# A change to a kernel

A Trainium2 kernel in raw Bass. Each change is traced through the code before it is run; then its result is given, and at the end why.

## The inputs

From the reference program:

~~~python
D_MODEL = 1024
BATCH = 1
SEQ = 512
DEPTH = 2
GRID_W = 64
CTX_LEN = 256
N_MIXERS = 2
N_MLA = (DEPTH + 1) // 2
N_HYENA = DEPTH // 2
MLA_HEADS = 16
QK_NOPE = 64
QK_ROPE = 32
QK_DIM = QK_NOPE + QK_ROPE
V_HEAD = 64
Q_LORA = 512
KV_LORA = 256
ROPE_THETA = 10000.0
Q_BLOCK = 128
HY_BANDS = 16
HY_POS_DIM = 1 + 2 * HY_BANDS
HY_FILTER_HIDDEN = 64
HY_DECAY_SLOW = math.log(100.0) / 1.5
HY_DECAY_FAST = math.log(100.0) / 0.3
HY_FILTER_INIT = 0.02
D_FF = 2816
EPS = 1e-6
F32 = jnp.float32
DEPTH_2 = 1
SSM_WIDTH = D_MODEL // 2
SSM_GROUP_SIZE = 16
SSM_GROUPS = SSM_WIDTH // SSM_GROUP_SIZE
SSM_STATE = 64
DT_MIN = 1e-3
DT_MAX = 1e-1
POOL_WIDTH = D_MODEL // 2
POOL_WINDOWS = (2, 4, 8, 16)
POOL_GROUPS = len(POOL_WINDOWS)
POOL_GROUP = POOL_WIDTH // POOL_GROUPS
N_IN = 2 * SSM_WIDTH + 2 * POOL_WIDTH + 2 * D_MODEL
_drawn_inputs = setup_inputs
def setup_inputs(seed=0):
    out = dict(first_inputs(seed))
    for name, value in second_inputs(seed + 1).items():
        if name != "x":
            out[name + "_2"] = value
    return out
def setup_inputs(seed=0):
    import zlib
    import numpy as np
    out = dict(_drawn_inputs(seed))
    spreads = {}
    factors = {'mla_g_q': 8.0,
     'hy_b_out': 8.0,
     'ffn_conv_b': 2.734,
     'b_in_2': 7.982,
     'ssm_log_dt_2': 45.384,
     'ssm_lam_re_2': 64.0,
     'ssm_lam_im_2': 38.432,
     'ssm_b_re_2': 54.736,
     'ssm_b_im_2': 58.968,
     'ssm_c_re_2': 56.36,
     'ssm_c_im_2': 55.88,
     'ssm_b_glu_2': 54.767}
    for name, (base, spread) in spreads.items():
        noise = np.random.default_rng([zlib.crc32(name.encode()), seed]).standard_normal(out[name].shape)
        drawn = base * np.exp(spread * noise) if base else spread * noise
        out[name] = jnp.asarray(drawn.astype(out[name].dtype))
    for name, factor in factors.items():
        out[name] = (out[name] * factor).astype(out[name].dtype)
    return out
~~~

## The kernel

This version passes the check below. Parts that the changes do not touch are left out, as marked.

~~~python
import math
from contextlib import ExitStack, contextmanager
import numpy as np
import concourse.bass as bass
from concourse import mybir
F32 = mybir.dt.float32
F32R = mybir.dt.float32r
ALU = mybir.AluOpType
ACT = mybir.ActivationFunctionType
AX = mybir.AxisListType
ds = bass.ds
P = 128
D = 1024
L = 512
LC = 256
LK = L + LC
KD = D // P
HEADS = 16
NOPE, ROPE, VH = 64, 32, 64
QL, KVL = 512, 256
DFF = 2816
KF = DFF // P
NUP = 2 * KF
GROUPS, GC, ST = 32, 16, 64
# ... lines 25 to 31 stand in the diff
HID_F = 64
ROUND = 1.5 * 2.0 ** 23
TWO_PI = 2.0 * math.pi
PI_A = 6.28125
PI_B = 1.93500518798828125e-3
PI_C = TWO_PI - PI_A - PI_B
LN2_A = 0.693359375
LN2_B = math.log(2.0) - LN2_A
# ... lines 40 to 49 left out
PARAMS = [("modb", 96), ("gmix", 16), ("gffn", 16), ("gq", 4), ("gkv", 2), ("hbin", 24), ("hcw", 72),
          ("hcb", 24), ("hdb", 8), ("hbo", 8), ("fcw", 2 * 3 * NUP), ("fcb", 2 * NUP), ("gfin", 8),
          ("g2", 8), ("bin2", 32), ("sd", 4), ("bglu", 4), ("pscale", 4), ("gfin2", 8),
          ("logdt", NM), ("lre", NM), ("lim", NM), ("tcol", 4), ("invc", 64)]
# ... lines 54 to 76 left out
def build(nc, a):
    with ExitStack() as ctx:
# ... lines 79 to 81 left out
        def place(name, shape, dt, at=None):
# ... lines 83 to 88 left out
        def sem(name):
            return ctx.enter_context(nc.semaphore(name))
# ... lines 91 to 99 left out
        SC = place("SC", [P, 128], F32)
# ... lines 101 to 106 left out
        IDENT = place("IDENT", [P, P], F32)
        H2T = place("H2T", [P, L], F32)
        SL = place("SL", [P, 4, NM], F32)
        PW = place("PW", [P, 2, 4, NM], F32)
        big = where[0]
        class Region:
            def __init__(self, at=None):
                self.at = big if at is None else at
            def put(self, name, shape, dt=F32):
                t = place(name, shape, dt, at=self.at)
                self.at = (self.at + 4 * int(np.prod(shape[1:])) + 31) // 32 * 32
                return t
# ... lines 119 to 132 left out
        MX = [Region(r.at - 4 * 8 * L - 4 * 4 * LK + 4 * D * i).put(f"MX{i}", [P, D]) for i in range(3)]
# ... lines 134 to 143 left out
        cc_at = r.at
        CCB = r.put("CCB", [P, D])
        CK32 = Region(cc_at).put("CK32", [P, 2, LK])
        XSQ = Region(hc_at).put("XSQ", [P, KD, L])
        r = Region()
# ... lines 149 to 151 left out
        SSQA = r.put("SSQA", [P, LK])
        RTA = r.put("RTA", [P, LK])
        K1 = r.put("K1", [P, L])
        r = Region(pt_at + 4 * 6 * L)
# ... lines 156 to 161 left out
        r = Region()
        hidh_at, hidl_at = r.at, r.at + 4 * KF * L
        HIDH = r.put("HIDH", [P, KF, L], F32R)
        HIDL = r.put("HIDL", [P, KF, L], F32R)
        ZA = r.put("ZA", [P, L])
        ZG = r.put("ZG", [P, L])
        HID = r.put("HID", [P, L])
        t_at = r.at
        SSQ = r.put("SSQ", [P, L])
        RT = r.put("RT", [P, L])
        TN = [r.put(f"TN{i}", [P, L]) for i in range(2)]
# ... lines 173 to 195 stand in the diff
        TV = r.put("TV", [P, NC5])
        PHA, PHB = ZA, ZG
        r = Region()
        VP = r.put("VP", [P, KD, L])
        X1 = r.put("X1", [P, KD, L])
        pq_at = r.at
# ... lines 202 to 210 left out
        r = Region(pq_at)
# ... lines 212 to 215 left out
        r = Region(hl_at)
        G = r.put("G", [P, 8, L])
        r = Region(top)
# ... lines 219 to 221 left out
        r = Region()
        UA = r.put("UA", [P, 4, L])
        ZAB = r.put("ZAB", [P, 8, L])
        cb_at = r.at
# ... lines 226 to 229 left out
        GAB = r.put("GAB", [P, 16, L])
        PAD = 16
        ub_at = r.at
        UB = r.put("UB", [P, 4, PAD + L])
# ... lines 234 to 248 left out
        w_at = r.at
# ... lines 250 to 252 left out
        r = Region(t_at)
        YAH = r.put("YAH", [P, 4, L], F32R)
        YAL = r.put("YAL", [P, 4, L], F32R)
        PBUF = [Region(w_at + 4096 * i).put(f"PBUF{i}", [P, PAD + L]) for i in range(2)]
        HBG = SC[:, 120:124]
        HB = SC[:, 104:120]
        r = Region()
        MH = r.put("MH", [P, KD, L], F32R)
        ML = r.put("ML", [P, KD, L], F32R)
        d_bt = nc.dram_tensor("s5_bt", (P, 2 * T5, 4 * P), F32).ap()
        d_bb = nc.dram_tensor("s5_bb", (P, 2, NM * 2 * GC), F32).ap()
        d_cb = nc.dram_tensor("s5_cb", (P, 2, T5 * NM * 2 * GC), F32).ap()
        d_kb = nc.dram_tensor("s5_kb", (P, 4 * T5 * P), F32).ap()
        d_cs = nc.dram_tensor("s5_cs", (P, 2, NM * NC5), F32).ap()
# ... lines 267 to 269 left out
        def par(name, k=0, n=1):
            return PAR[:, COL[name] + k:COL[name] + k + n]
        def par_at(name, k):
            return PAR[:, ds(k + COL[name], 1)]
        tile_loaded = [sem(f"tile_loaded{i}") for i in range(2)]
        tile_hi = sem("tile_hi")
        tile_split = sem("tile_split")
        tile_done = sem("tile_done")
        names = """par_in x_in ctx_in c_in cc_in first_in0 first_in1 first_in2 first_in3 mod_in0 mod_in1 tab_in
# ... lines 279 to 286 stand in the diff
        BY_POOL = (0, 2, 4, 6, 8, 10, 12, 13)
        FROM_ONE = "pt s_tr pv hid ml".split()
        NORMS = ["x0", "ctx", "cq", "ckx", "ckc", "ffn0", "hy", "ffn1", "fin", "n2", "fin2"]
        NTILES = dict(x0=8, ctx=8, cq=4, ckx=2, ckc=2, ffn0=8, hy=8, ffn1=8, fin=0, n2=8, fin2=0)
        NINDEX = {n: k for k, n in enumerate(NORMS)}
        NBASE, _n = {}, 0
# ... lines 293 to 295 left out
        GAIN = dict(x0=lambda k: (AB[:, 0, k:k + 1], AB[:, 1, k:k + 1]),
                    ctx=lambda k: (AB[:, 2, k:k + 1], AB[:, 3, k:k + 1]),
                    cq=lambda k: (par("gq", k), None), ckx=lambda k: (par("gkv", k), None),
                    ckc=lambda k: (par("gkv", k), None))
        for n in ("ffn0", "hy", "ffn1"):
            GAIN[n] = GAIN["x0"]
        GAIN["n2"] = lambda k: (par("g2", k), None)
# ... lines 303 to 309 left out
        def mod(layer, part, k=0, n=KD):
            at = 48 * layer + KD * part + k
            return MOD[:, at:at + n]
# ... lines 313 to 342 left out
        def pe_hyena(pe, linear, first_two, stat, mm3, chunk):
            def taps(c, n):
                pe.wait_ge(S["h2c"], n + 1)
# ... lines 346 to 419 left out
            pe.wait_ge(S["ylo"], 8)
# ... lines 421 to 425 left out
        def act_hyena(act, norm, squares, load_table):
            def window(n, c, tt, i=0):
                act.wait_ge(S["tap_read"], n)
                act.activation(WN[:, :], ADEC[:, 512 * c:512 * c + 512], ACT.Exp,
                               scale=par_at("tcol", tt)).then_inc(S["window"], 1)
                act.wait_ge(S["pq"], n + 1)
                act.copy(PH[:, ds(tt, 1), :].rearrange("p a n -> p (a n)"), TP[:, :]).then_inc(S["pqh"], 1)
                act.copy(QH[:, ds(tt, 1), :].rearrange("p a n -> p (a n)"), TF[:, :]).then_inc(S["pqh"], 1)
# ... lines 434 to 441 left out
            def values_hi(c, tt):
                act.wait_ge(S["tv"], 4 * c + tt + 1)
                act.copy(UTH[:, tt, :], bank(6 + tt % 2)).then_inc(S["uth"], 1)
# ... lines 445 to 463 left out
            def spectrum_copies(c):
                for f in range(4):
# ... lines 466 to 470 left out
                    for part in range(2):
                        act.copy(DT[part][:, :], bank(4 * ((f + 1) % 2) + 2 + part)).then_inc(S["hcopy"], 1)
            def y_hi(n):
                act.wait_ge(S["iev"], n + 1)
                act.copy(HH[:, n, :], X1[:, n, :]).then_inc(S["yhi"], 1)
# ... lines 476 to 490 left out
        def dve_hyena(dve, norm, link, own, columns, sums_ready, add_squares):
            def filter_time(n, tt):
                if not (isinstance(n, int) and n == 0):
                    dve.wait_ge(S["tapmm"], n)
                dve.tensor_copy(H2C[:, :], H2T[:, ds(tt * P, P)]).then_inc(S["h2c"], 1)
            def taps(n, tt, first):
# ... lines 497 to 504 left out
                dve.tensor_tensor(TF[:, :], TF[:, :], TG[:, :], ALU.subtract).then_inc(S["pq"], 1)
                at = (slice(None), ds(tt, 1), slice(None))
# ... lines 507 to 586 left out
            for n in range(8):
                dve.wait_ge(S["yhi"], n + 1)
                dve.tensor_tensor(HL[:, n, :], X1[:, n, :], HH[:, n, :].bitcast(F32), ALU.subtract
                                  ).then_inc(S["ylo"], 1)
# ... lines 591 to 599 left out
        def s5(k):
            return S5[:, k, :] if k >= 0 else SL[:, k + 4, :]
        (MG45, FT5, FH5, FL5, Z5, AN5, K5, R5, SN5, HS5, E5, NR5, NI5, DEN5, CR5, CI5, TMP5, DT5, MAG5
         ) = range(-4, 15)
        def row_half(g):
            return slice(ST * g, ST * g + ST)
        def dve_setup(dve, link, reduce_angle):
            def tt(out, x, y, op):
                link(dve.tensor_tensor(out, x, y, op))
            def exp(x, out, less_one=None):
                k, r, q, two_k = s5(K5), s5(R5), s5(TMP5), s5(CR5)
                link(dve.tensor_scalar(r, x, 88.72, -88.03, ALU.min, ALU.max))
                link(dve.tensor_scalar(k, r, 1.0 / math.log(2.0), ROUND, ALU.mult, ALU.add))
                link(dve.tensor_scalar(k, k, ROUND, None, ALU.subtract))
                for part in (LN2_A, LN2_B):
                    link(dve.scalar_tensor_tensor(r, k, -part, r, ALU.mult, ALU.add))
                link(dve.tensor_scalar(q, r, 1.0 / math.factorial(8), None, ALU.mult))
                for n in range(7, 0, -1):
                    link(dve.scalar_tensor_tensor(q, q, 1.0 / math.factorial(n), r, ALU.add, ALU.mult))
                link(dve.tensor_scalar(two_k.bitcast(mybir.dt.int32), k, 127.0, 2.0 ** 23, ALU.add, ALU.mult))
                tt(q, q, two_k, ALU.mult)
                tt(out, q, two_k, ALU.add)
                if less_one is not None:
                    link(dve.scalar_tensor_tensor(less_one, two_k, -1.0, q, ALU.add, ALU.add))
# ... lines 624 to 631 left out
            def coefficients():
                dve.wait_ge(S["s5a"], 2)
                tt(s5(HS5), s5(HS5), s5(HS5), ALU.mult)
                link(dve.tensor_scalar(s5(HS5), s5(HS5), 2.0, None, ALU.mult))
                link(dve.scalar_tensor_tensor(s5(NR5), s5(E5), 1.0, s5(HS5), ALU.add, ALU.mult))
                tt(s5(NR5), s5(E5), s5(NR5), ALU.subtract)
                tt(s5(NI5), s5(MAG5), s5(SN5), ALU.mult)
                tt(s5(DEN5), par("lre", 0, NM), par("lre", 0, NM), ALU.mult)
                tt(s5(TMP5), par("lim", 0, NM), par("lim", 0, NM), ALU.mult)
                tt(s5(DEN5), s5(DEN5), s5(TMP5), ALU.add)
                link(dve.reciprocal(s5(DEN5), s5(DEN5)))
                for out, p, q, op in ((CR5, NR5, NI5, ALU.add), (CI5, NI5, NR5, ALU.subtract)):
                    tt(s5(out), s5(p), par("lre", 0, NM), ALU.mult)
                    tt(s5(TMP5), s5(q), par("lim", 0, NM), ALU.mult)
                    tt(s5(out), s5(out), s5(TMP5), op)
                    tt(s5(out), s5(out), s5(DEN5), ALU.mult)
            def pw(part, q):
                return PW[:, part, q - 1, :]
            def square_of(out, q):
                tt(s5(TMP5), pw(1, q), pw(1, q), ALU.mult)
                tt(pw(0, out), pw(0, q), pw(0, q), ALU.mult)
                tt(pw(0, out), pw(0, out), s5(TMP5), ALU.subtract)
                link(dve.scalar_tensor_tensor(pw(1, out), pw(0, q), 2.0, pw(1, q), ALU.mult, ALU.mult))
            def powers():
                link(dve.tensor_scalar(pw(0, 1), s5(NR5), 1.0, None, ALU.add))
                link(dve.tensor_copy(pw(1, 1), s5(NI5)))
                square_of(2, 1)
                tt(s5(TMP5), pw(1, 2), pw(1, 1), ALU.mult)
                tt(pw(0, 3), pw(0, 2), pw(0, 1), ALU.mult)
                tt(pw(0, 3), pw(0, 3), s5(TMP5), ALU.subtract)
                tt(s5(TMP5), pw(1, 2), pw(0, 1), ALU.mult)
                tt(pw(1, 3), pw(0, 2), pw(1, 1), ALU.mult)
                tt(pw(1, 3), pw(1, 3), s5(TMP5), ALU.add)
# ... lines 665 to 752 stand in the diff
                                             PS[r, 2, :].rearrange("p (a c) -> p a c", c=2 * GC)))
                    for i in range(4):
                        dve.scalar_tensor_tensor(KLAG[:, i, 0, :], IDENT[:, :], par("sd", i), KLAG[:, i, 0, :],
                                                 ALU.mult, ALU.add).then_inc(S["klag"], 1)
            def quarter(k, c):
                v = SL[:, k + 4, :].rearrange("p (h i m) -> p h m i", h=2, i=2)
                m = 2 * (c % 2)
                return v[:, c // 2, m:m + 2, :].unsqueeze(3).to_broadcast([P, 2, 2, NC5])
            def phases(c):
                t = TV[:, :].unsqueeze(1).unsqueeze(1).to_broadcast([P, 2, 2, NC5])
                pa, pb = [T[:, :].rearrange("p (m i k) -> p m i k", m=2, i=2) for T in (PHA, PHB)]
                if c == 0:
                    dve.wait_ge(S["tv_in"], 16)
                tt(pb, quarter(FT5, c), t, ALU.mult)
                tt(pa, quarter(FH5, c), t, ALU.mult)
                link(dve.tensor_scalar(PHB[:, :], PHB[:, :], ROUND, ROUND, ALU.add, ALU.subtract))
                tt(PHA[:, :], PHA[:, :], PHB[:, :], ALU.subtract)
                tt(pb, quarter(FL5, c), t, ALU.mult)
                dve.tensor_tensor(PHA[:, :], PHA[:, :], PHB[:, :], ALU.add).then_inc(S["ph"], 1)
            def sine(c):
                dve.wait_ge(S["wv"], 4 * c + 4)
# ... lines 774 to 790 stand in the diff
                    act.copy(STG[k][:, :], bank(2 + k)).then_inc(S["bt_ev"], 1)
# ... lines 792 to 807 stand in the diff
                act.wait_ge(S[f"tab_out{c % 2}"], 32)
            act.activation(s[:, :], PHA[:, :], ACT.Sin, scale=math.pi).then_inc(S["wv"], 1)
            act.wait_ge(S["wv"], 4 * c + 2)
            act.activation(PHA[:, :], PHB[:, :], ACT.Sin, bias=SC[:, 6:7], scale=-math.pi).then_inc(S["wv"], 1)
            act.activation(co[:, :], PHB[:, :], ACT.Sin, bias=SC[:, 6:7], scale=-TWO_PI).then_inc(S["wv"], 1)
        def tables_out(act, c):
            act.wait_ge(S["wv"], 4 * c + 4)
            act.dma_start(d_cs[:, 0, 512 * c:512 * c + 512], COW[c % 2][:, :]).then_inc(S[f"tab_out{c % 2}"], 16)
# ... lines 816 to 822 stand in the diff
                    pe.wait_ge(S["bt_ev"], c - 3)
                for i in range(4):
                    m = pe.transpose(PS[:, 2 + n, i * P:(i + 1) * P],
                                     BBD[:, c % 2, c // 2, 4 * i:4 * i + 4, :].rearrange("p m c -> p (m c)"),
# ... lines 827 to 839 stand in the diff
            for j in range(4):
                ring("in2a", a["win2a"], j)
            sp.wait_ge(tile_done, FIRST_TILE["in2a"])
            sp.wait_ge(S["bt_out"], 16 * 2 * T5)
            sp.dma_start(BT[:, :, :, :].rearrange("p c i n -> p c (i n)"), d_bt).then_inc(S["bt_in"], 16)
            sp.wait_ge(S["tab_out0"], 64)
            sp.wait_ge(S["tab_out1"], 64)
            sp.dma_start(CS[:, :, :], d_cs).then_inc(S["cs_in"], 16)
            ring("in2a", a["win2a"], 4)
            ring("in2a", a["win2a"], 5)
            sp.wait_ge(S["klag_out"], 16)
            sp.dma_start(KB2[:, :, :, :].rearrange("p i q c -> p (i q c)"), d_kb).then_inc(S["kb_in"], 16)
            ring("in2a", a["win2a"], 6)
            sp.wait_ge(S["cbd_out"], 32)
            sp.dma_start(CB2[:, :, :, :, :].rearrange("p r q m c -> p r (q m c)"), d_cb).then_inc(S["cb_in"], 16)
            ring("in2a", a["win2a"], 7)
            for st, w in (("zab", "wzab"), ("ga", "wga")):
                with sp.Fori(0, 4) as i:
# ... lines 858 to 873 left out
        def pe_second(pe, linear, first_two, stat, mm3, chunk):
# ... lines 875 to 882 left out
            def drive(hh):
                pe.wait_ge(S["p2ev"], 2 * hh + 2)
                if hh:
                    pe.wait_ge(S["burd"], hh)
                else:
                    pe.wait_ge(S["bt_in"], 16)
# ... lines 889 to 898 left out
            def read_out(hh):
                if hh:
                    pe.wait_ge(S["gel"], 2 * hh)
                else:
                    pe.wait_ge(S["kb_in"], 16)
                    pe.wait_ge(S["cb_in"], 16)
# ... lines 905 to 916 left out
            def fill(stage, j, f):
                pe.wait_ge(S["p2ev"], f - 1)
# ... lines 919 to 938 left out
            pe.wait_ge(S["pll"], 4)
# ... lines 940 to 977 left out
        def act_second(act, norm, squares, load_table):
            act.wait_ge(S["stat"], NINDEX["fin"] + 1)
            act.activation(RT[:, :], bank(7), ACT.Sqrt, bias=SC[:, 0:1], scale=1.0 / D).then_inc(S["sqrt"], 1)
# ... lines 981 to 984 left out
            def fill(f, stage, j):
                act.wait_ge(tile_done, FIRST_TILE[stage] + j + 1)
                src = bank(f % 2)
                if f < 4:
                    ins = act.activation(UA[:, f, :], src, ACT.Identity, bias=par("bin2", f), scale=1.0)
                elif f < 8:
                    ins = act.activation(UB[:, f - 4, PAD:PAD + L], src, ACT.Identity, bias=par("bin2", f + 4), scale=1.0)
                elif f < 16:
                    ins = act.activation(ZAB[:, f - 8, :], src, ACT.Silu,
                                         bias=par("bin2", f - 4 if f < 12 else f), scale=1.0)
                else:
                    ins = act.activation(GAB[:, f - 16, :], src, ACT.Tanh, bias=HB[:, f - 16:f - 15], scale=0.5)
                ins.then_inc(S["p2ev"], 1)
            def pooled_hi(g):
                act.wait_ge(S["pool"], g + 1)
                act.copy(PLH[:, g, :], TY[g % 2][:, :]).then_inc(S["plh"], 1)
# ... lines 1001 to 1012 left out
            for j in range(8):
# ... lines 1014 to 1016 left out
                if j == 4:
                    ssm_out(1)
                    for k in range(4):
                        act.wait_ge(S["gel"], k + 1)
                        act.copy(YH[:, k, :], UA[:, k, :]).then_inc(S["yh"], 1)
            for g in range(4):
                act.wait_ge(S["ybf"], g + 1)
                act.copy(PLH[:, g, :], TY[g % 2][:, :]).then_inc(S["ybh"], 1)
            for j in range(4):
                act.wait_ge(tile_done, FIRST_TILE["glu"] + j + 1)
                act.activation(TS[j][:, :], bank(GLU_BANK[j]), ACT.Tanh, bias=HBG[:, j:j + 1],
                               scale=0.5).then_inc(S["sg"], 1)
            for j in range(4):
# ... lines 1030 to 1033 left out
                act.copy(YAH[:, j, :], TS[j][:, :]).then_inc(S["yah"], 1)
# ... lines 1035 to 1046 left out
            act.activation(RT[:, :], bank(7), ACT.Sqrt, bias=SC[:, 0:1], scale=1.0 / D).then_inc(S["sqrt"], 1)
        def dve_second(dve, norm, link, own, reduce_angle, add_squares, sums_ready):
            def tt(out, x, y, op):
                link(dve.tensor_tensor(out, x, y, op))
# ... lines 1051 to 1062 left out
            dve.tensor_copy(SC[:, 10:11], ONES[:, 0:1]).then_inc(S["radd"], 1)
# ... lines 1064 to 1069 left out
            def rotate(hh):
                dve.wait_ge(S["bmm"], hh + 1)
                if hh == 0:
                    dve.wait_ge(S["cs_in"], 16)
# ... lines 1074 to 1084 left out
            def scan(hh):
                for w in (WA, WB):
                    for mm in range(4):
                        for i2 in range(2):
                            m = 4 * (2 * hh + i2) + mm
                            ins = dve.tensor_tensor_scan(w[:, mm, i2, :], SL[:, 0, m:m + 1].to_broadcast([P, NC5]),
                                                         w[:, mm, i2, :], 0.0, ALU.mult, ALU.add)
                    link(ins)
            def states(hh):
# ... lines 1094 to 1102 left out
                dve.tensor_tensor(sre, sre, sim, ALU.subtract).then_inc(S["prd"], 1)
# ... lines 1104 to 1107 left out
            def pooled(g):
                win = 2 << g
                dve.wait_ge(S["p2ev"], 4 + g + 1)
# ... lines 1111 to 1117 left out
                if g >= 2:
                    dve.wait_ge(S["pll"], g - 1)
                link(dve.scalar_tensor_tensor(out[:, :], src[:, PAD:PAD + L], 1.0 / win, u, ALU.mult, ALU.subtract))
                tt(out[:, 0:win], src[:, PAD:PAD + win], par("invc", 16 * g, win), ALU.mult)
                dve.tensor_tensor(out[:, 0:win], out[:, 0:win], u[:, 0:win], ALU.subtract).then_inc(S["pool"], 1)
            def pooled_lo(g):
                dve.wait_ge(S["plh"], g + 1)
                dve.tensor_tensor(PLL[:, g, :], TY[g % 2][:, :], PLH[:, g, :].bitcast(F32), ALU.subtract
                                  ).then_inc(S["pll"], 1)
# ... lines 1127 to 1144 left out
            def lo(out, src, hi, sem):
                dve.tensor_tensor(out, src, hi.bitcast(F32), ALU.subtract).then_inc(sem, 1)
# ... lines 1147 to 1156 left out
            dve.wait_ge(S["p2ev"], 16)
# ... lines 1158 to 1177 left out
            dve.wait_ge(S["p2ev"], 32)
# ... lines 1179 to 1211 left out
        block = ctx.enter_context(nc.Block())
        @block.sync
        def _(sp):
# ... lines 1215 to 1239 left out
            sp.dma_start(PAR[:, :], a["par"]).then_inc(S["par_in"], 16)
# ... lines 1241 to 1278 left out
        def _(pool):
            pool.memset(ONES[:, :], 1.0).then_inc(S["pchain"], 1)
            pool.memset(SC[:, 0:1], EPS).then_inc(S["pchain"], 1)
            pool.memset(IDENT[:, :], 0.0).then_inc(S["pchain"], 1)
            for k, name in enumerate(FROM_ONE):
                pool.memset(SC[:, 32 + k:33 + k], 0.0).then_inc(S[name], 1)
# ... lines 1285 to 1287 left out
            def split(stage, j, i=0, per=0):
# ... lines 1289 to 1299 left out
                pool.tensor_tensor(WL[s][:, 0:n], RAW[s][:, 0:n], WH[s][:, 0:n].bitcast(F32),
                                   ALU.subtract).then_inc(tile_split, 1)
# ... lines 1302 to 1342 left out
        def _(pe):
# ... lines 1344 to 1356 left out
            def linear(stage, j, xh, xl, evac, i=0, per=0, kn=KD, tiles=1, hidden=None, heads=False, ready=None):
# ... lines 1358 to 1360 left out
                for h in range(tiles):
                    t = FIRST_TILE[stage] + j * tiles + h
                    pe.wait_ge(tile_split, i * (per * tiles) + (t + 1))
                    for k in range(kn):
                        kk = h * kn + k
                        if hidden is not None:
                            pe.wait_ge(S["hidl"], hidden + kk + 1)
# ... lines 1368 to 1515 left out
            with pe.Fori(0, 3) as i:
# ... lines 1517 to 1522 left out
            with pe.Fori(0, 3) as i:
                for j in range(2):
                    linear("wo", 2 + j, HH, HL, (S["resid"], 0), i, 2)
            for l in range(2):
                if l == 1:
                    pe_hyena(pe, linear, first_two, stat, mm3, chunk)
                stat(f"ffn{l}", SSQ)
                first_two(f"up{l}", f"ffn{l}")
                def up_pair(n, i=0, per=0):
# ... lines 1532 to 1551 stand in the diff
                           hidden=KF * l if j == 0 else None)
                with pe.Fori(0, 3) as i:
                    for j in range(2):
                        linear(f"down{l}", 2 + j, HIDH, HIDL, (S["resid"], RBASE[f"down{l}"]), i, 2, kn=11, tiles=2)
            pe_second(pe, linear, first_two, stat, mm3, chunk)
        @block.scalar
        def _(act):
# ... lines 1559 to 1565 left out
            def root(name, w, dn, rt):
# ... lines 1567 to 1569 left out
                act.activation(rt[:, 0:w], bank(7, w), ACT.Sqrt, bias=SC[:, 0:1], scale=1.0 / dn
                               ).then_inc(S["sqrt"], 1)
            def norm(name, dst, w, dn, rt, tn, tm, shift=0):
                if name != "x0":
                    root(name, w, dn, rt)
                for k in range(NTILES[name]):
# ... lines 1576 to 1580 left out
                    if bias is None:
                        act.copy(out, src).then_inc(S["nh"], 1)
                    else:
                        act.activation(out, src, ACT.Identity, bias=bias, scale=1.0).then_inc(S["nh"], 1)
# ... lines 1585 to 1612 left out
            for j in range(4):
# ... lines 1614 to 1616 left out
                act.copy(C32[:, j, :], bank((OBASE["dq"] + j) % 2)).then_inc(S["cq_ev"], 1)
# ... lines 1618 to 1621 left out
            for j in range(2):
                b = OBASE["kv"] + 2 * j
                act.wait_ge(S["kv_x"], j + 1)
                act.copy(CK32[:, j, 0:L], bank(b % 2)).then_inc(S["ckv_ev"], 1)
                act.wait_ge(tile_done, FIRST_TILE["kv"] + j + 1)
                act.copy(CK32[:, j, L:LK], bank((b + 1) % 2, LC)).then_inc(S["ckv_ev"], 1)
# ... lines 1628 to 1656 left out
            def turn_copy(h, kt, i=0, per=0):
# ... lines 1658 to 1660 left out
                act.copy(PT[:, kt, :], bank(6 + kt % 2)).then_inc(S["pt"], 1)
# ... lines 1662 to 1692 left out
            def ffn_up(l, i, o=0):
                n = KF * l + o
                t = FIRST_TILE[f"up{l}"] + 2 * o
                for half, buf in ((0, ZA), (1, ZG)):
                    act.wait_ge(tile_done, i * 2 + (t + half + 1))
                    if half == 0:
                        act.wait_ge(S["hid"], i + n + 1)
                    c = KF * half + l * NUP + o
                    act.activation(buf[:, :], bank((OBASE[f"up{l}"] + half) % 2), ACT.Identity,
                                   scale=par_at("fcw", i + (l * 3 * NUP + NUP + KF * half + o)),
                                   bias=par_at("fcb", i + c)).then_inc(S["za"], 1)
                    if half == 0:
                        if l == 0 and o < LAST0:
                            act_drives(act, o)
                        if l == 1 and o < LAST1:
                            act_reads(act, o)
                act.wait_ge(S["zc"], i * 2 + (2 * n + 2))
                act.activation(ZG[:, :], ZG[:, :], ACT.Silu).then_inc(S["silu"], 1)
                act.wait_ge(S["hid"], i + (n + 1) + 1)
                act.copy(HIDH[:, ds(i + o, 1), :].rearrange("p a n -> p (a n)"), HID[:, :]
                         ).then_inc(S["hidh"], 1)
# ... lines 1714 to 1716 left out
            with act.Fori(0, 3) as i:
                for j in range(2):
                    squares("wo", 2 + j, i, 2)
            for l in range(2):
                if l == 1:
                    act_hyena(act, norm, squares, load_table)
                act.wait_ge(S["ab"], 2 if l == 0 else 4)
                norm(f"ffn{l}", HH, L, D, RT, TN, TM)
                load_table(ACT.Silu)
                if l == 0:
# ... lines 1727 to 1735 stand in the diff
                            squares("down0", j, i, 2)
                    continue
                act.dma_start(SCC[:, :, :, :], a["s5bc"][:, 2:4]).then_inc(S["s5c_in"], 16)
                act.dma_start(TV[:, :], a["tvec"]).then_inc(S["tv_in"], 16)
                act.wait_ge(S["bb_out"], 16)
# ... lines 1741 to 1747 stand in the diff
                    squares("down1", j)
                    if 1 <= j < 5:
                        tables_out(act, j - 1)
                    if j < 4:
                        waves(act, j)
                    if j == 4:
                        load_table(ACT.Sqrt)
            act_second(act, norm, squares, load_table)
        @block.vector
        def _(dve):
            own = Tally(S["dchain"])
            def link(ins):
                v = own.up()
                ins.then_inc(S["dchain"], 1)
                dve.wait_ge(S["dchain"], v)
# ... lines 1763 to 1765 left out
            def norm(name, src, dst_h, dst_l, w, rt, tn, tm, shift=0):
                if name != "x0":
                    inverse(name, w, rt)
                def low(k):
# ... lines 1770 to 1774 left out
                    if bias is None:
                        ins = dve.tensor_tensor(dst_l[:, k, shift:shift + w], t, hi, ALU.subtract)
                    else:
                        ins = dve.scalar_tensor_tensor(dst_l[:, k, shift:shift + w], t, bias, hi, ALU.add,
                                                       ALU.subtract)
                    ins.then_inc(S["nl"], 1)
# ... lines 1781 to 1804 left out
            for j in range(16):
# ... lines 1806 to 1808 left out
                ins = dve.tensor_tensor_reduce(C32[:, 2 * (j % 2):2 * (j % 2) + 2, :].rearrange("p a n -> p (a n)"),
# ... lines 1810 to 1813 left out
                if j in BY_POOL:
                    ins.then_inc(S["mod_used"], 1)
# ... lines 1816 to 1827 left out
            dve.tensor_copy(SC[:, 2:3], ONES[:, 0:1]).then_inc(S["ab"], 1)
# ... lines 1829 to 1831 left out
            for j in range(4):
                dve.wait_ge(S["cq_sq"], j + 1)
                if j == 0:
                    ins = dve.tensor_copy(SSQA[:, 0:L], MX[0][:, 0:L])
                else:
                    dve.wait_ge(S["cq_add"], j)
                    ins = dve.tensor_tensor(SSQA[:, 0:L], SSQA[:, 0:L], MX[j % 2][:, 0:L], ALU.add)
                ins.then_inc(S["cq_add"] if j < 3 else S["ssq"], 1)
# ... lines 1840 to 1845 left out
            dve.tensor_copy(SC[:, 3:4], ONES[:, 0:1]).then_inc(S["ssq"], 1)
# ... lines 1847 to 1860 left out
            dve.tensor_copy(SC[:, 4:5], ONES[:, 0:1]).then_inc(S["ssq"], 1)
# ... lines 1862 to 1890 left out
            def out_lo(h, i=0, per=0):
                v = slice(VH * (h % 2), VH * (h % 2) + VH)
                at = (v, ds(i * (per // 2) + h // 2, 1), slice(None))
                dve.wait_ge(S["ohi"], i * per + (h + 1))
                dve.tensor_tensor(HL[at].rearrange("p a n -> p (a n)"), PS[v, 4 + h % 2, :],
                                  HH[at].rearrange("p a n -> p (a n)").bitcast(F32),
                                  ALU.subtract).then_inc(S["olo"], 1)
# ... lines 1898 to 1956 left out
            def conv_side(buf, bk, w0, w2, z, zwait, i):
                dve.wait_ge(S["za"], zwait)
                link(dve.scalar_tensor_tensor(buf[:, 1:L], bank(bk)[:, 0:L - 1], w0, buf[:, 1:L],
                                              ALU.mult, ALU.add))
                dve.scalar_tensor_tensor(buf[:, 0:L - 1], bank(bk)[:, 1:L], w2, buf[:, 0:L - 1],
                                         ALU.mult, ALU.add).then_inc(S["zc"], 1)
            prepare_drives, prepare_reads, phases, sine = dve_setup(dve, link, reduce_angle)
            def ffn_up(l, i, o=0):
                n = KF * l + o
                for half, buf in ((0, ZA), (1, ZG)):
                    c = l * 3 * NUP + KF * half + o
                    conv_side(buf, (OBASE[f"up{l}"] + half) % 2, par_at("fcw", i + c),
                              par_at("fcw", i + (c + 2 * NUP)), None, i * 2 + (2 * n + half + 1), i)
                    if half == 0:
                        if l == 0 and o < LAST0:
                            prepare_drives(o)
                        if l == 1 and o < LAST1:
                            prepare_reads(o)
                dve.wait_ge(S["silu"], i + (n + 1))
                dve.wait_ge(S["zc"], i * 2 + (2 * n + 2))
                dve.tensor_tensor(HID[:, :], ZG[:, :], ZA[:, :], ALU.mult).then_inc(S["hid"], 1)
                dve.wait_ge(S["hidh"], i + (n + 1))
                dve.tensor_tensor(HIDL[:, ds(i + o, 1), :].rearrange("p a n -> p (a n)"), HID[:, :],
                                  HIDH[:, ds(i + o, 1), :].rearrange("p a n -> p (a n)").bitcast(F32),
                                  ALU.subtract).then_inc(S["hidl"], 1)
# ... lines 1982 to 1986 left out
            def sums_ready():
                dve.tensor_copy(SC[:, 3:4], ONES[:, 0:1]).then_inc(S["ssq"], 1)
# ... lines 1989 to 1997 left out
            for l in range(2):
# ... lines 1999 to 2005 left out
                if l == 0:
                    dve.wait_ge(S["bt_mm"], 2 * T5)
                    dve.wait_ge(S["bb_out"], 16)
                else:
                    dve.wait_ge(S["kmm"], 1)
                    dve.wait_ge(S["cbd_out"], 32)
# ... lines 2012 to 2029 left out
def constants():
# ... lines 2031 to 2043 left out
    sign = np.repeat([-1.0, 1.0, -1.0, 1.0], q)[:, None]
# ... lines 2045 to 2048 left out
    tt, ff = np.arange(L), np.arange(L)
# ... lines 2050 to 2066 left out
def lay_out(x):
# ... lines 2068 to 2110 left out
    packed = dict(
# ... lines 2112 to 2116 left out
        logdt=cols(np.repeat(x["ssm_log_dt_2"].reshape(GROUPS, 1), ST, axis=1)), lre=cols(x["ssm_lam_re_2"]),
# ... lines 2118 to 2131 left out
~~~

## The check

Each version is built for the chip and then run in the instruction-level simulator with its race detector on. The run must end, and the outputs must be finite and agree with the reference within bounds. A version can fail by a data race, a semaphore race, a deadlock, NaN or inf, wrong values, a read of memory that it has not written, or a refusal by the build. The simulator fills memory that was never written with NaN and refuses most reads of bytes that still belong to an earlier tile.

## Change 1, to the kernel above

~~~diff
--- before.py
+++ after.py
@@ -25,7 +25,7 @@
 NM = GROUPS * ST // P
 T5 = 4
 NC5 = L // T5
-LAST0, LAST1 = 13, 12
+LAST0, LAST1 = 14, 14
 EPS = 1e-6
 GRID_W = 64
 HY_BANDS = 16
@@ -173,23 +173,24 @@
         TM = [r.put(f"TM{i}", [P, L]) for i in range(2)]
         SQ = [r.put(f"SQ{i}", [P, L]) for i in range(2)]
         top = r.at
-        r = Region(hidh_at + 4 * LAST0 * L)
+        r = Region(hidh_at + 4 * 16 * L)
         SB = r.put("SB", [P, 2, NM, GC])
         BC = r.put("BC", [P, 2, NM, GC])
+        STG = [r.put(f"STG{i}", [P, L]) for i in range(4)]
+        assert r.at <= hidl_at
+        BBD = Region(hidl_at + 4 * LAST0 * L).put("BBD", [P, 2, T5, NM, 2 * GC])
+        r = Region(top)
         S5 = r.put("S5", [P, 20, NM])
-        STG = [r.put(f"STG{i}", [P, L]) for i in range(4)]
-        r = Region(r.at - 4 * 3 * L)
         XB = [r.put(f"XB{i}", [P, 3, NM, GC]) for i in range(2)]
-        assert r.at <= hidl_at
-        BBD = Region(hidl_at + 4 * (KF - 8) * L).put("BBD", [P, 2, T5, NM, 2 * GC])
         r = Region(hidh_at + 4 * LAST1 * L)
         SCC = r.put("SCC", [P, 2, NM, GC])
         BBK = r.put("BBK", [P, 2, NM, 2 * GC])
-        xc_at = r.at
+        CBD = [r.put("CBD1", [P, T5 + 1, NM, 2 * GC])]
+        assert r.at <= hidl_at
+        CBD.insert(0, Region(hidl_at + 4 * 17 * L).put("CBD0", [P, T5 + 1, NM, 2 * GC]))
+        r = Region(top)
         XC = [r.put(f"XC{i}", [P, T5, NM, GC]) for i in range(2)]
-        assert r.at <= hidl_at
-        KLAG = Region(xc_at).put("KLAG", [P, 4, T5, P])
-        CBD = Region(hidl_at + 4 * LAST1 * L).put("CBD", [P, 2, T5 + 1, NM, 2 * GC])
+        KLAG = Region(top).put("KLAG", [P, 4, T5, P])
         r = Region(top)
         SHW = [r.put(f"SHW{i}", [P, L]) for i in range(2)]
         COW = [r.put(f"COW{i}", [P, L]) for i in range(2)]
@@ -279,8 +280,8 @@
             filt_in consts silu_c mod_used ctx_mul ctx_sum modx ab ssq stat sqrt nt nh nl xsq fmm fa fsin cq_ev
             cq_sq cq_add radd kv_x ckv_ev krot v_ev proj qready kready vc s_ready smax sexp s_tr pt pv ohi
             olo rcp pnorm resid rsq hin g_in hev hz vp tapmm tap_read window pq pqh pql tv uth utl dft_h hcopy zd inv iev
-            yhi ylo h2c za zc silu hid hidh hidl s5b_in s5c_in bk_in tv_in s5a s5d bbd bb_out bt_mm bt_ev bt_out
-            cbd cbd_out kmm klag klag_out ph wv sn tab_out0 tab_out1 bt_in cs_in kb_in cb_in p2ev pool plh pll
+            yhi ylo h2c za zc silu hid hidh hidl s5b_in s5c_in bk_in tv_in s5a s5d zero bc bb0 bbd bb_out bt_mm bt_ev bt_out
+            cb0 cbd cbd_out kmm klag klag_out ph wv sn tab_out0 tab_out1 bt_in cs_in kb_in cb_in p2ev pool plh pll
             bmm burd prd cmm gel yh yl pmm ybf ybh ybl sg yaf yah yal amm mev mrg mh ml
             fin oready dchain achain pchain out_done""".split()
         S = {n: sem("s_" + n) for n in names}
@@ -665,88 +666,86 @@
                 square_of(4, 2)
                 tt(s5(MG45), s5(MAG5), s5(MAG5), ALU.mult)
                 tt(s5(MG45), s5(MG45), s5(MG45), ALU.mult)
-            def scaled_inputs():
+            def scaled_inputs(part):
                 dve.wait_ge(S["s5b_in"], 16)
                 wide_c = [s5(k).unsqueeze(2).to_broadcast([P, NM, GC]) for k in (CR5, CI5)]
                 pr = [X[:, 0, :, :] for X in XB]
-                for part, (b0, b1, op) in enumerate(((0, 1, ALU.subtract), (1, 0, ALU.add))):
-                    tt(pr[0], SB[:, b0, :, :], wide_c[0], ALU.mult)
-                    tt(pr[1], SB[:, b1, :, :], wide_c[1], ALU.mult)
-                    tt(BC[:, part, :, :], pr[0], pr[1], op)
+                tt(pr[0], SB[:, part, :, :], wide_c[0], ALU.mult)
+                tt(pr[1], SB[:, 1 - part, :, :], wide_c[1], ALU.mult)
+                dve.tensor_tensor(BC[:, part, :, :], pr[0], pr[1], ALU.add if part else ALU.subtract
+                                  ).then_inc(S["bc"], 1)
+                dve.wait_ge(S["bc"], part + 1)
             def power_wide(part, q0, n):
                 return PW[:, part, q0 - 1:q0 - 1 + n, :].unsqueeze(3).to_broadcast([P, n, NM, GC])
             def over_powers(x, n):
                 return x.unsqueeze(1).to_broadcast([P, n, NM, GC])
-            def drive_part(part):
-                op = ALU.add if part else ALU.subtract
+            def drive_products(part):
                 tt(XB[0][:, :, :, :], power_wide(0, 1, 3), over_powers(BC[:, part, :, :], 3), ALU.mult)
                 tt(XB[1][:, :, :, :], power_wide(1, 1, 3), over_powers(BC[:, 1 - part, :, :], 3), ALU.mult)
+            def drive_sums(part):
+                if part == 0:
+                    dve.wait_ge(S["zero"], 4)
                 for g in range(2):
                     r, c = row_half(g), slice(GC * g, GC * g + GC)
-                    link(dve.tensor_copy(BBD[r, part, 0, :, c], BC[r, part, :, :]))
-                    ins = dve.tensor_tensor(BBD[r, part, 1:4, :, c], XB[0][r, :, :, :], XB[1][r, :, :, :], op)
-                    if part and g:
-                        ins.then_inc(S["bbd"], 1)
-                    else:
-                        link(ins)
+                    dve.tensor_tensor(BBD[r, part, 1:4, :, c], XB[0][r, :, :, :], XB[1][r, :, :, :],
+                                      ALU.add if part else ALU.subtract).then_inc(S["bbd"], 1)
+                dve.wait_ge(S["bbd"], 2 * part + 2)
             def prepare_drives(n):
                 if n == 0:
-                    link(dve.memset(SC[:, 6:7], math.pi / 2))
-                    link(dve.memset(BBD[:, :, :, :, :], 0.0))
+                    exp(par("logdt", 0, NM), s5(DT5))
                 if n == 1:
-                    exp(par("logdt", 0, NM), s5(DT5))
-                if n == 2:
                     tt(s5(Z5), par("lre", 0, NM), s5(DT5), ALU.mult)
                     tt(s5(AN5), par("lim", 0, NM), s5(DT5), ALU.mult)
                     reduce_angle(s5(AN5), s5(K5))
                     dve.tensor_scalar(s5(AN5), s5(AN5), math.pi, -math.pi, ALU.min, ALU.max).then_inc(S["s5d"], 1)
                     dve.wait_ge(S["s5d"], 1)
+                if n == 2:
                     turn_split()
                 if n == 3:
                     exp(s5(Z5), s5(MAG5), s5(E5))
                 if n == 4:
                     coefficients()
                 if n == 5:
+                    scaled_inputs(0)
+                if n == 6:
+                    scaled_inputs(1)
+                if n == 7:
                     powers()
-                if n == 6:
-                    scaled_inputs()
-                if n == 7:
-                    drive_part(0)
                 if n == 8:
-                    drive_part(1)
+                    drive_products(0)
+                if n == 9:
+                    drive_sums(0)
+                if n == 10:
+                    drive_products(1)
+                if n == 11:
+                    drive_sums(1)
             def prepare_reads(n):
                 if n == 0:
-                    link(dve.memset(CBD[:, :, :, :, :], 0.0))
-                if n == 1:
-                    dve.wait_ge(S["s5c_in"], 16)
-                    for part, sign in ((0, 1.0), (1, -1.0)):
-                        for g in range(2):
-                            r = row_half(g)
-                            link(dve.tensor_scalar(CBD[r, part, 0, :, GC * g:GC * g + GC], SCC[r, part, :, :], sign,
-                                                   None, ALU.mult))
-                if n in (2, 4):
-                    part = n // 2 - 1
+                    link(dve.memset(SC[:, 6:7], math.pi / 2))
+                if n in (1, 5):
+                    part = n // 4
+                    if n == 1:
+                        dve.wait_ge(S["s5c_in"], 16)
                     tt(XC[0][:, :, :, :], power_wide(0, 1, T5), over_powers(SCC[:, part, :, :], T5), ALU.mult)
-                    tt(XC[1][:, :, :, :], power_wide(1, 1, T5), over_powers(SCC[:, 1 - part, :, :], T5), ALU.mult)
-                if n == 3:
-                    for g in range(2):
-                        r = row_half(g)
-                        tt(CBD[r, 0, 1:T5 + 1, :, GC * g:GC * g + GC], XC[0][r, :, :, :], XC[1][r, :, :, :],
-                           ALU.subtract)
-                if n == 5:
-                    for g in range(2):
-                        r = row_half(g)
-                        ins = dve.scalar_tensor_tensor(CBD[r, 1, 1:T5 + 1, :, GC * g:GC * g + GC], XC[0][r, :, :, :],
-                                                       -1.0, XC[1][r, :, :, :], ALU.mult, ALU.subtract)
-                        if g:
-                            ins.then_inc(S["cbd"], 1)
-                            dve.wait_ge(S["cbd"], 1)
-                        else:
-                            link(ins)
-                if n == 6:
-                    link(dve.memset(KLAG[:, :, :, :], 0.0))
-                if n == 8:
+                if n in (2, 6):
+                    tt(XC[1][:, :, :, :], power_wide(1, 1, T5), over_powers(SCC[:, 1 - n // 4, :, :], T5), ALU.mult)
+                if n in (3, 4):
+                    g = n - 3
+                    r = row_half(g)
+                    if n == 3:
+                        dve.wait_ge(S["zero"], 14)
+                    dve.tensor_tensor(CBD[0][r, 1:T5 + 1, :, GC * g:GC * g + GC], XC[0][r, :, :, :],
+                                      XC[1][r, :, :, :], ALU.subtract).then_inc(S["cbd"], 1)
+                    dve.wait_ge(S["cbd"], g + 1)
+                if n in (7, 8):
+                    g = n - 7
+                    r = row_half(g)
+                    dve.scalar_tensor_tensor(CBD[1][r, 1:T5 + 1, :, GC * g:GC * g + GC], XC[0][r, :, :, :],
+                                             -1.0, XC[1][r, :, :, :], ALU.mult, ALU.subtract).then_inc(S["cbd"], 1)
+                    dve.wait_ge(S["cbd"], g + 3)
+                if n == 11:
                     dve.wait_ge(S["kmm"], 1)
+                    dve.wait_ge(S["zero"], 18)
                     for mm in range(4):
                         r = slice(32 * mm, 32 * mm + 32)
                         link(dve.tensor_copy(KLAG[r, :, :, r].rearrange("p i q c -> p (i q) c"),
@@ -774,17 +773,29 @@
                 dve.scalar_tensor_tensor(SHW[c % 2][:, :], SHW[c % 2][:, :], 2.0, PHA[:, :], ALU.mult, ALU.mult
                                          ).then_inc(S["sn"], 1)
             return prepare_drives, prepare_reads, phases, sine
+        def clear(act, block):
+            act.activation(block, IDENT[:, 0:1].to_broadcast([P, block.shape[1]]), ACT.Identity, scale=0.0
+                           ).then_inc(S["zero"], 1)
         def act_drives(act, n):
-            if n == 3:
+            if n < 4:
+                clear(act, BBD[:, n // 2, 2 * (n % 2):2 * (n % 2) + 2, :, :].rearrange("p s m c -> p (s m c)"))
+            if n == 4:
                 act.wait_ge(S["s5d"], 1)
                 act.activation(s5(SN5), s5(AN5), ACT.Sin).then_inc(S["s5a"], 1)
                 act.activation(s5(HS5), s5(AN5), ACT.Sin, scale=0.5).then_inc(S["s5a"], 1)
-            if n == 9:
-                act.wait_ge(S["bbd"], 1)
+            if n in (8, 9):
+                part = n - 8
+                act.wait_ge(S["bc"], 2)
+                act.wait_ge(S["zero"], 4)
+                for g in range(2):
+                    r = row_half(g)
+                    act.copy(BBD[r, part, 0, :, GC * g:GC * g + GC], BC[r, part, :, :]).then_inc(S["bb0"], 1)
+            if n == 10:
+                act.wait_ge(S["bb0"], 4)
                 act.dma_start(d_bb, BBD[:, :, 0, :, :].rearrange("p r m c -> p r (m c)")).then_inc(S["bb_out"], 16)
-            if n in (10, 11):
+            if n in (12, 13):
                 for k in range(4):
-                    c = 4 * (n - 10) + k
+                    c = 4 * (n - 12) + k
                     act.wait_ge(S["bt_mm"], c + 1)
                     if c >= 4:
                         act.wait_ge(S["bt_out"], 16 * 4)
@@ -792,16 +803,35 @@
                     act.wait_ge(S["bt_ev"], c + 1)
                     act.dma_start(d_bt[:, c, :], STG[k][:, :]).then_inc(S["bt_out"], 16)
         def act_reads(act, n):
+            if n < 2:
+                flat = CBD[n][:, :, :, :].rearrange("p q m c -> p (q m c)")
+                for k in range(5):
+                    clear(act, flat[:, 512 * k:512 * k + 512])
+            if n in (2, 3):
+                part = n - 2
+                act.wait_ge(S["zero"], 14)
+                act.wait_ge(S["s5c_in"], 16)
+                for g in range(2):
+                    r = row_half(g)
+                    act.activation(CBD[part][r, 0, :, GC * g:GC * g + GC], SCC[r, part, :, :], ACT.Identity,
+                                   scale=-1.0 if part else 1.0).then_inc(S["cb0"], 1)
             if n == 6:
-                act.wait_ge(S["cbd"], 1)
-                for part in range(2):
-                    act.dma_start(d_cb[:, part, :], CBD[:, part, 1:T5 + 1, :, :].rearrange("p q m c -> p (q m c)")
-                                  ).then_inc(S["cbd_out"], 16)
+                act.wait_ge(S["cbd"], 2)
             if n == 9:
+                act.wait_ge(S["cbd"], 4)
+                for k in range(4):
+                    clear(act, KLAG[:, k, :, :].rearrange("p q c -> p (q c)"))
+            if n in (6, 9):
+                part = n // 9
+                act.dma_start(d_cb[:, part, :], CBD[part][:, 1:T5 + 1, :, :].rearrange("p q m c -> p (q m c)")
+                              ).then_inc(S["cbd_out"], 16)
+            if n == 12:
                 act.wait_ge(S["klag"], 4)
                 act.dma_start(d_kb, KLAG[:, :, :, :].rearrange("p i q c -> p (i q c)")).then_inc(S["klag_out"], 16)
         def waves(act, c):
             s, co = SHW[c % 2], COW[c % 2]
+            if c == 0:
+                act.wait_ge(S["klag_out"], 16)
             act.wait_ge(S["ph"], c + 1)
             act.activation(PHB[:, :], PHA[:, :], ACT.Abs).then_inc(S["wv"], 1)
             if c >= 2:
@@ -816,7 +846,8 @@
             act.wait_ge(S["sn"], c + 1)
             act.dma_start(d_cs[:, 1, 512 * c:512 * c + 512], SHW[c % 2][:, :]).then_inc(S[f"tab_out{c % 2}"], 16)
         def turn_drives(pe, k):
-            pe.wait_ge(S["bbd"], 1)
+            pe.wait_ge(S["bbd"], 4)
+            pe.wait_ge(S["bb0"], 4)
             for n in range(4):
                 c = 4 * k + n
                 if k:
@@ -827,13 +858,14 @@
                                      IDENT[:, :])
                 m.then_inc(S["bt_mm"], 1)
         def lag_products(pe):
-            pe.wait_ge(S["cbd"], 1)
+            pe.wait_ge(S["cbd"], 4)
+            pe.wait_ge(S["cb0"], 4)
             pe.wait_ge(S["bk_in"], 16)
             for i in range(4):
                 for mm in range(4):
                     for part in range(2):
                         m = pe.matmul(PS[32 * mm:32 * mm + 32, 2, i * P:(i + 1) * P].rearrange("p (q c) -> p q c", q=T5),
-                                      BBK[:, part, 4 * i + mm, :], CBD[:, part, 0:T5, 4 * i + mm, :],
+                                      BBK[:, part, 4 * i + mm, :], CBD[part][:, 0:T5, 4 * i + mm, :],
                                       start=part == 0, stop=part == 1)
             m.then_inc(S["kmm"], 1)
         def sp_second(sp, ring):
@@ -1532,20 +1564,20 @@
                     for j in range(2):
                         linear(f"up{l}", 2 * n + j, HH, HL, (S["zc"], NUP * l), i, per)
                 if l == 0:
-                    with pe.Fori(0, 9) as i:
+                    with pe.Fori(0, 11) as i:
                         up_pair(1, i, 2)
                     turn_drives(pe, 0)
-                    up_pair(10)
+                    up_pair(12)
                     turn_drives(pe, 1)
-                    up_pair(11)
+                    up_pair(13)
+                    with pe.Fori(0, 8) as i:
+                        up_pair(14, i, 2)
+                else:
                     with pe.Fori(0, 10) as i:
-                        up_pair(12, i, 2)
-                else:
-                    with pe.Fori(0, 7) as i:
                         up_pair(1, i, 2)
                     lag_products(pe)
-                    with pe.Fori(0, 14) as i:
-                        up_pair(8, i, 2)
+                    with pe.Fori(0, 11) as i:
+                        up_pair(11, i, 2)
                 for j in range(2):
                     pe.wait_ge(S["zc"], NUP * (l + 1) - 1 + j)
                     linear(f"down{l}", j, HIDH, HIDL, (S["resid"], RBASE[f"down{l}"]), kn=11, tiles=2,
@@ -1727,9 +1759,11 @@
                     act.dma_start(SB[:, :, :, :], a["s5bc"][:, 0:2]).then_inc(S["s5b_in"], 16)
                     for n in range(LAST0):
                         ffn_up(0, 0, n)
+                    for n in range(LAST0, 16):
+                        ffn_up(0, 0, n)
                     act.wait_ge(S["bt_out"], 16 * 2 * T5)
-                    with act.Fori(0, KF - LAST0) as i:
-                        ffn_up(0, i, LAST0)
+                    with act.Fori(0, KF - 16) as i:
+                        ffn_up(0, i, 16)
                     load_table(ACT.Sqrt)
                     with act.Fori(0, 4) as i:
                         for j in range(2):
@@ -1741,7 +1775,8 @@
                 act.dma_start(BBK[:, :, :, :].rearrange("p r m c -> p r (m c)"), d_bb).then_inc(S["bk_in"], 16)
                 for n in range(LAST1):
                     ffn_up(1, 0, n)
-                act.wait_ge(S["klag_out"], 16)
+                act.wait_ge(S["cbd_out"], 32)
+                act.wait_ge(S["kmm"], 1)
                 with act.Fori(0, KF - LAST1) as i:
                     ffn_up(1, i, LAST1)
                 for j in range(8):
~~~

### Trace

1. Hunks in order.
 - `LAST0, LAST1` become 14, 14.
 - Placement: SB, BC and STG at HIDH slot 16. BBD at HIDL slot 14. S5, XB, XC and KLAG at `top`. CBD splits into CBD1 (after BBK) and CBD0 (HIDL slot 17).
 - Semaphores `zero`, `bc`, `bb0`, `cb0` are added.
 - The DVE setup is re-cut over iterations. Its memsets of BBD, CBD and KLAG go, and its block-0 copies go to ScalarE.
 - ScalarE gains `clear`, block-0 copies, and later DMAs. `waves` gains the `klag_out` wait.
 - PE waits rise to `bbd` 4, `bb0` 4, `cbd` 4, `cb0` 4. Pair loops are re-cut.
 - The ScalarE loops split at 16, and the layer-1 wait becomes `cbd_out` 32 and `kmm` 1.

2. Space, in bytes. A HID slot is 2048, and 22 slots are 45056. SB starts at 32768: 2048 + 2048 + 4·2048 gives 45056, equal to `hidl_at`, so the assert holds. BBD starts at 28672 in HIDL and takes 2·4·16·32·4 = 16384, ending at 45056. SCC starts at 28672: 2048 + BBK 4096 + CBD1 5·16·32·4 = 10240 gives 45056. CBD0 starts at 34816 and also ends at 45056. At `top`, S5 1280 + XB 6144 = 7424; XC is 8192, KLAG 8192, SHW and COW 8192. TV begins at top + 8192, clear of all of them. `CBD.insert(0, ...)` makes index 0 CBD0. Nothing passes the old end of `top`.

3. Pair counts. Layer 0 on PE: `first_two` is pair 0, `Fori(0, 11)` is 1 to 11, then 12, 13, and `Fori(0, 8)` from 14 is 14 to 21. Layer 1: 0, 1 to 10, lag products, 11 to 21. ScalarE: 14 + 2 + 6 = 22 and 14 + 8 = 22. The counts agree.

4. Is BBD zeroed everywhere before use? `clear` at n = 0..3 takes `BBD[:, n//2, 2*(n%2):2*(n%2)+2]`, blocks of 2·512 = 1024 columns, four blocks, `zero` 1 to 4. The source is `IDENT[:, 0:1].to_broadcast`, finite, times scale 0.0, so zero results. IDENT came from setup, and PE transposes with it earlier feed ScalarE copies. `drive_sums(0)` has `dve.wait_ge(S["zero"], 4)`, and ScalarE itself waits for 4 before block 0. Both writers follow the clear.

5. Layer-0 arithmetic order. n=0 exp of logdt; n=1 angle and `s5d`; n=2 turn split; n=3 exp; n=4 coefficients waiting on `s5a` 2. ScalarE at n=4 waits `s5d` 1, then does two Sin writes. DVE waits there for an instruction that needs only DVE n=1. Could the Sin collide with the turn split? The body is left out; the old order also let ScalarE start after `s5d` while the split ran, and only S5 rows move. `scaled_inputs` part 0 is SB0·CR − SB1·CI; part 1 is SB1·CR + SB0·CI, as in the old pair table. `dve.wait_ge(S["bc"], part + 1)` orders reuse of XB block 0. `powers` at 7 precedes products at 8. XB is rewritten at 10 after `bbd` 2. Final counts: `bc` 2, `bbd` 4, `bb0` 4.

6. PE `turn_drives(0)` comes after pair 11 and waits `bbd` 4 (DVE n=11, first half) and `bb0` 4 (ScalarE n=9). Neither needs pair 12. ScalarE n=12 evacuates c=0..3 after pair 12's first half, which PE issues after the transposes. `turn_drives(1)` then needs `bt_ev` 1 to 4, given at n=12. ScalarE n=13 handles c=4..7 after `bt_out` 64. No cycle. The transposes use banks 2 to 5, while up pairs alternate banks 0 and 1.

7. When are those bytes given to the hidden tiles? HIDL slot 14 falls on BBD. DVE has `wait_ge(S["bt_mm"], 2 * T5)` = 8 and `bb_out` 16. Its loop lines are left out, but the waits stand with the loops. HIDH slots 14 and 15 hold nothing else, so ScalarE may write them early. Slot 16 begins SB; ScalarE first waits `bt_out` 128, which covers the STG DMAs and, through `bt_mm` and `bbd`, DVE's reads of SB and BC.

8. Layer 1 clears: each CBD flat is 5·512 = 2560 = 5·16·32. Ten clears take `zero` to 14. DVE waits 14 at n=3; ScalarE waits 14 before block 0 with sign 1.0 or −1.0. Product indices: n=1 and 5 give part 0 and 1; n=2 and 6 give SCC 1 and SCC 0. XC is rewritten at n=5 after `cbd` 2. Part 1 is −XC0 − XC1, as before.

9. The d_cb DMAs: part 0 at n=6 after `cbd` 2; part 1 at n=9 after `cbd` 4. Both follow the clears through DVE's wait on 14. `cbd_out` reaches 32 as `sp_second` expects. `lag_products` reads blocks 0 to 3 after `cbd` 4 and `cb0` 4, which PE reaches before pair 11. DVE's `kmm` wait sits at n=11, so PE does not need it first.

10. KLAG lies on XC. Could the clear hit unread products? ScalarE n=9 waits `cbd` 4, the last XC read. Four clears of 512 columns take `zero` to 18, and DVE n=11 waits for 18 before its copies. The DMA at n=12 waits `klag` 4. SHW and COW lie on KLAG: ScalarE's `klag_out` 16 wait in `waves` at c=0 comes before their first writes, and DVE's sine follows `wv`.

11. After layer 1's python loop: HIDH slot 14 begins SCC. ScalarE waits `cbd_out` 32 and `kmm` 1, covering CBD1 and BBK reads; SCC's DVE reads lie behind `cbd`. HIDL slots 14 to 16 are free, and DVE waits the same pair before 17.

12. `SC[:, 6:7]` is now set in layer 1, n=0. Its printed readers are the Sin calls in `waves`, behind `ph`. Any hyena use of that column would be in left-out lines.

13. Operands: ScalarE copies over 64 partitions from 0 or 64, fp32 SBUF. DVE pairs start in one quadrant, as the Trainium skill's VectorE page asks. PSUM is read only in the KLAG copies, one PSUM input each.

14. `top` in layer 0 is newly used by S5 and XB. The lines after the other `r = Region(top)` are left out, so an early load there cannot be excluded or asserted.

15. Weighing: no printed line shows a fault. The riskiest new access is ScalarE's clear of KLAG over XC, closed by `act.wait_ge(S["cbd"], 4)`. The residual risk is unseen use of `top`. The forecast is that the version passes.

Verdict before the run: it passes the check (chance of passing: 80 in 100).

### Result

The version passed the check. It also gave the right result on a Trainium2 chip.

## Why change 1 passed

A near version deadlocked:

~~~text
DeadlockException: Deadlock detected!
simulate(): machine quiescent with 17 timeline(s) still parked — deadlock:
  core 0 I-10747: parked on SemWait { wait: SyncWait { sync_type: semaphore, id: 193, ant_name: Some("s_zero"), wait_mode: sem_ge_imm, wait_value: Some(20), wait_reg: None }, receive_overhead_ns: 7 }
  core 0 I-11446: parked on SemWait { wait: SyncWait { sync_type: semaphore, id: 103, ant_name: Some("tile_split"), wait_mode: sem_ge_reg, wait_value: None, wait_reg: Some("SP_tmp_741") }, receive_overhead_ns: 0 }
[cut]
~~~

From that version to this one:

~~~diff
--- before.py
+++ after.py
@@ -746,5 +746,5 @@
                 if n == 11:
                     dve.wait_ge(S["kmm"], 1)
-                    dve.wait_ge(S["zero"], 20)
+                    dve.wait_ge(S["zero"], 18)
                     for mm in range(4):
                         r = slice(32 * mm, 32 * mm + 32)
~~~

The easiest place to break is the count on `zero`, now raised one at a time by ScalarE's `clear`, whose activation ends in `.then_inc(S["zero"], 1)`. Layer 0 clears BBD in four blocks at `n < 4`, giving 4. Layer 1 clears two CBD buffers in `for k in range(5)`, giving 14, then KLAG in `for k in range(4)`, giving 18. No other printed line raises it. The three thresholds are 4, 14 and 18, so `dve.wait_ge(S["zero"], 18)` is met exactly when the KLAG clears have landed, before VectorE fills the diagonal blocks.

The clears can be reached: ScalarE issues them at `n == 9` after `act.wait_ge(S["cbd"], 4)`, which VectorE reaches at `n == 8`. That wait also ends the XC reads before KLAG overwrites those bytes.

The near version asked for 20. The message shows a wait on `s_zero` with wait_value 20 still parked: two increments that no line supplies. The parked `tile_split` wait is likely a consequence, the weight stream stalling behind VectorE.

The deciding rule comes from the code and the message: a wait above the total of all increments never returns. The other orderings that the printed lines show rest on other waits, among them those on `bc`, `bbd`, `bb0`, `bt_mm`, `bt_out`, `cbd`, `cb0`, `cbd_out`, `kmm` and `klag_out`.

The trace in hindsight. The forecast was right. Steps 4, 8 and 10 decided it: 4, 14 and 18 are correct counts. Step 5 is false in "an instruction that needs only DVE n=1": ScalarE reaches its `n == 4` work only after `act.wait_ge(S["hid"], i + n + 1)`, here 5, of which one is the starting increment, so after VectorE has finished pairs 0 to 3; the close still stands. The same wait shows that "the old order also let ScalarE start after `s5d` while the split ran" is false for both orders: the split at `n == 2` is over before the Sin writes, which stand at `n == 4` in the new order and stood at `n == 3` in the old one. Step 13 is false in "PSUM is read only in the KLAG copies": `act.copy(STG[k][:, :], bank(2 + k))` and `conv_side` read it too. Step 4 rests on a guess about how IDENT's writer is ordered; steps 5, 7, 12 and 14 touch left-out lines. The passing run settles, for this version, the doubt about `top`, and the printed `hid` wait settles the one about the turn split; the chip result was also right.

To carry over. When zeroing moves to another engine and is counted by one semaphore, add up every increment over all layers and loops, compare each wait with that running total, and check that the last increment does not depend on anything that the waiter does only after that wait.
